# A change to a kernel

A Trainium2 kernel in raw Bass. Each change is traced through the code before it is run; then its result is given, and at the end why.

## The inputs

From the reference program:

~~~python
D_MODEL = 1024
BATCH = 1
SEQ = 1024
DEPTH = 1
N_META = 16
EPS = 1e-6
MLA_HEADS = 8
Q_LORA_RANK = 384
KV_LORA_RANK = 256
QK_NOPE_DIM = 128
QK_ROPE_DIM = 64
V_HEAD_DIM = 128
MLA_WIDTH = MLA_HEADS * V_HEAD_DIM
ROPE_THETA = 10000.0
Q_BLOCK = 128
HGRN_KEY_DIM = 128
HGRN_HEADS = D_MODEL // HGRN_KEY_DIM
HGRN_VAL_DIM = D_MODEL // HGRN_HEADS
HGRN_K_WIDTH = HGRN_HEADS * HGRN_KEY_DIM
HGRN_V_WIDTH = HGRN_HEADS * HGRN_VAL_DIM
CHUNK = 64
SUB_CHUNK = 16
N_SUB = CHUNK // SUB_CHUNK
HGRN_PAD = CHUNK - N_META
D_FF = -(-8 * D_MODEL // (3 * 256)) * 256
IN_SIZES = [Q_LORA_RANK, KV_LORA_RANK, QK_ROPE_DIM,
            HGRN_K_WIDTH, HGRN_K_WIDTH, HGRN_K_WIDTH, HGRN_V_WIDTH, HGRN_V_WIDTH,
            D_MODEL, D_MODEL]
IN_WIDTH = int(sum(IN_SIZES))
IN_SPLIT = [int(v) for v in np.cumsum(IN_SIZES)[:-1]]
kernel_name = "hybrid_mla_hgrn2_gated_encoder"
_drawn_inputs = setup_inputs
def setup_inputs(seed: int = 0) -> dict:
    key = jax.random.key(seed)
    ks = jax.random.split(key, 20)
    f32 = jnp.float32
    nrm = lambda k, shape, fan_in: jax.random.normal(k, shape, f32) * fan_in ** -0.5
    gain = lambda k, shape: 1.0 + 0.02 * jax.random.normal(k, shape, f32)
    return {
        "x": jax.random.normal(ks[0], (BATCH, SEQ, D_MODEL), f32),
        "meta_tokens": jax.random.normal(ks[1], (N_META, D_MODEL), f32),
        "g_mix_pre": gain(ks[2], (DEPTH, D_MODEL)),
        "w_in": nrm(ks[3], (DEPTH, D_MODEL, IN_WIDTH), D_MODEL),
        "g_cq": gain(ks[4], (DEPTH, Q_LORA_RANK)),
        "g_ckv": gain(ks[5], (DEPTH, KV_LORA_RANK)),
        "w_uq": nrm(ks[6], (DEPTH, Q_LORA_RANK, MLA_HEADS * (QK_NOPE_DIM + QK_ROPE_DIM)), Q_LORA_RANK),
        "w_ukv": nrm(ks[7], (DEPTH, KV_LORA_RANK, MLA_HEADS * (QK_NOPE_DIM + V_HEAD_DIM)), KV_LORA_RANK),
        "lb_logits": 0.1 * jax.random.normal(ks[8], (DEPTH + 1, 2, HGRN_K_WIDTH), f32),
        "g_hgrn": gain(ks[9], (DEPTH, HGRN_VAL_DIM)),
        "w_o": nrm(ks[10], (DEPTH, D_MODEL, D_MODEL), D_MODEL),
        "g_mix_post": gain(ks[11], (DEPTH, D_MODEL)),
        "g_ffn_pre": gain(ks[12], (DEPTH, D_MODEL)),
        "w_gate": nrm(ks[13], (DEPTH, D_MODEL, D_FF), D_MODEL),
        "w_up": nrm(ks[14], (DEPTH, D_MODEL, D_FF), D_MODEL),
        "w_down": nrm(ks[15], (DEPTH, D_FF, D_MODEL), D_FF),
        "g_ffn_post": gain(ks[16], (DEPTH, D_MODEL)),
    }
def setup_inputs(seed=0):
    import zlib
    import numpy as np
    out = dict(_drawn_inputs(seed))
    spreads = {}
    factors = {'meta_tokens': 2.798,
     'g_cq': 8.0,
     'g_ckv': 8.0,
     'lb_logits': 22.475,
     'g_hgrn': 25.128,
     'g_mix_post': 3.428,
     'g_ffn_pre': 3.474,
     'g_ffn_post': 17.473}
    for name, (base, spread) in spreads.items():
        noise = np.random.default_rng([zlib.crc32(name.encode()), seed]).standard_normal(out[name].shape)
        drawn = base * np.exp(spread * noise) if base else spread * noise
        out[name] = __import__('jax').numpy.asarray(drawn.astype(out[name].dtype))
    for name, factor in factors.items():
        out[name] = (out[name] * factor).astype(out[name].dtype)
    return out
~~~

## The kernel

This version passes the check below. Parts that the changes do not touch are left out, as marked.

~~~python
from contextlib import ExitStack
import numpy as np
import concourse.bass as bass
from concourse import mybir
F32 = mybir.dt.float32
F32R = mybir.dt.float32r
U32 = mybir.dt.uint32
ACT = mybir.ActivationFunctionType
ALU = mybir.AluOpType
AX = mybir.AxisListType
P = 128
D = 1024
SEQ = 1024
META = 16
L = SEQ + META
EPS = 1e-6
KT = D // P
HEADS = 8
# ... lines 19 to 22 left out
FT = D_FF // P
# ... lines 24 to 27 left out
HALF = 512
# ... lines 29 to 33 left out
class At:
    def __init__(self, base, j=None, step=1):
        self.base, self.j, self.step = base, j, step
    def count(self, per, k, lag=0):
        n = (self.base - lag) * per + k
        return n if self.j is None else self.j * (per * self.step) + n
    def index(self):
        return self.base if self.j is None else self.j * self.step + self.base
class Signal:
    def __init__(self, sem, per):
        self.sem, self.per = sem, per
    def wait(self, eng, at, k, lag=0):
        n = at.count(self.per, k, lag)
        if at.j is None and n <= 0:
            return
        assert at.j is not None or n > 0
        eng.wait_ge(self.sem, n)
# ... lines 51 to 56 left out
        self.raw, self.hi, self.lo = (sb(f"w_{n}", [P, 2 * KT * P], dt)
                                      for n, dt in (("raw", F32), ("hi", F32R), ("lo", F32R)))
        self.sem_in = [Signal(t.sem(f"w_in{i}"), 3 * 16) for i in range(2)]
        self.hi_done, self.lo_done = Signal(t.sem("w_hi_done"), 6), Signal(t.sem("w_lo_done"), 6)
# ... lines 61 to 70 left out
def normalize_and_values(nc, t, hn_hi, hn_lo, weights):
    with ExitStack() as c:
        def sb(name, shape, dt=F32):
            return c.enter_context(nc.sbuf_tensor(name, shape, dt))
        X = sb("X", [P, KT, L])
        square = [t.raw[:, i * L:(i + 1) * L] for i in range(2)]
        square_sum, rs = t.raw[:, 2 * L:3 * L], t.raw[:, 3 * L:4 * L]
# ... lines 78 to 85 left out
        bank = [c.enter_context(nc.psum_tensor(f"n_bank{i}", [P, HALF], F32)) for i in range(BANKS)]
        sem = t.sem
        consts_in, lb_in = sem("consts_in"), sem("lb_in")
        x_in = [sem(f"x_in{k}") for k in range(KT)]
# ... lines 90 to 205 left out
                def weight_lo(part):
                    i = part % 2
                    pool.wait_ge(vw_hi_done, part + 1)
                    pool.tensor_tensor(vw_lo[i], vw_raw[i], vw_hi[i].bitcast(F32), ALU.subtract
                                       ).then_inc(vw_lo_done, 1)
# ... lines 211 to 251 left out
FWD, BWD = 0, 1
# ... lines 253 to 256 left out
        self.after = [sum(len(x) for x in chunks[:s + 1]) for s in range(6)]
# ... lines 258 to 287 left out
def hgrn_heads(nc, t, hn_hi, hn_lo, weights):
    with ExitStack() as c:
        def sb(name, shape, dt=F32):
            return c.enter_context(nc.sbuf_tensor(name, shape, dt))
        w_raw, w_hi, w_lo, w_in, w_hi_done, w_lo_done = weights.of_blocks()
# ... lines 293 to 297 left out
        q, gate = sb("q", [P, SEQ]), sb("gate", [P, SEQ])
# ... lines 299 to 307 left out
        square = sb("o_square", [P, HALF])
        rs = square
        r = sb("r", [P, HALF])
        waited = sb("waited", [P, 1])
        bank = [c.enter_context(nc.psum_tensor(f"h_bank{i}", [P, HALF], F32)) for i in range(8)]
        ends_bank, in_bank, o_bank, u_bank = bank[4:8]
        def signal(name, per):
            return Signal(t.sem(name), per)
# ... lines 316 to 318 left out
        key_done, q_done, gate_done, sums_done = (signal("key_done", 2), signal("q_done", 1),
                                                  signal("gate_done", 2), signal("sums_done", 2))
# ... lines 321 to 325 left out
        o_done, o_squared, o_summed = signal("o_done", 2), signal("o_squared", 2), signal("o_summed", 2)
# ... lines 327 to 342 left out
        def place(dd, name, g=0):
# ... lines 344 to 437 left out
                def weight_hi(p, s):
                    w_in[s % 2].wait(act, p, 16 * (s // 2 + 1))
                    proj_done.wait(act, p, projections(p).after[s - 2] if s >= 2 else 0)
                    act.copy(w_hi[s % 2][:], w_raw[s % 2][:]).then_inc(w_hi_done.sem, 1)
# ... lines 442 to 604 left out
                def weight_lo(p, s):
                    w_hi_done.wait(dve, p, s + 1)
                    dve.tensor_tensor(w_lo[s % 2][:], w_raw[s % 2][:], w_hi[s % 2][:].bitcast(F32),
                                      ALU.subtract).then_inc(w_lo_done.sem, 1)
# ... lines 609 to 722 left out
def dram_head(x, i):
    return x[bass.ds(i, 1)].rearrange("a p n -> (a p) n")
# ... lines 725 to 727 left out
class Latents:
    def __init__(self, t, weights, memory, semaphores):
        def sb(name, shape, dt=F32):
# ... lines 731 to 736 stand in the diff
        self.table = sb("rope_table", [P, L])
        self.weights = (*(x[0] for x in weights.blocks()),
                        signal("aw_in", 16), signal("aw_hi_done", 1), signal("aw_lo_done", 1))
def latents(nc, t, lat):
    with ExitStack() as c:
        def sb(name, shape, dt=F32):
            return c.enter_context(nc.sbuf_tensor(name, shape, dt))
        w_raw = [sb(f"lw_raw{i}", [P, KVT, HALF]) for i in range(2)]
        w_hi = [sb(f"lw_hi{i}", [P, KVT, HALF], F32R) for i in range(2)]
        w_lo = [sb(f"lw_lo{i}", [P, KVT, HALF], F32R) for i in range(2)]
        aw_raw, aw_hi, aw_lo, aw_in, aw_hi_done, aw_lo_done = lat.weights
        TILES = [("ckv", 0), ("ckv", 1), ("cq", 0), ("cq", 1), ("cq", 2)]
# ... lines 749 to 751 left out
        square = {x: sb(f"l_square_{x[0]}{x[1]}", [P, width[x[0]]]) for x in TILES}
        rs = {n: sb(f"rs_{n}", [P, width[n]]) for n in ("ckv", "cq")}
        hi, lo = ({n: lat.parts[n, x] for n in ("ckv", "cq")} for x in ("hi", "lo"))
        turned = sb("kr_turned", [P, L])
        stage = [sb(f"mv_stage{i}", [P, HALF]) for i in range(2)]
        bank = [c.enter_context(nc.psum_tensor(f"l_bank{i}", [P, HALF], F32)) for i in range(8)]
        sum_banks = {"cq": bank[3:5], "ckv": bank[5:8]}
        sem = t.sem
        w_in, table_in = [sem(f"lw_in{i}") for i in range(2)], sem("table_in")
        w_hi_done, w_lo_done = sem("lw_hi_done"), sem("lw_lo_done")
# ... lines 762 to 770 left out
        with nc.Block() as block:
# ... lines 772 to 798 left out
                def weight_hi(b):
                    act.wait_ge(w_in[b], 16)
                    act.copy(w_hi[b][:], w_raw[b][:]).then_inc(w_hi_done, 1)
# ... lines 802 to 862 left out
            def _(pe):
# ... lines 864 to 877 left out
                for u, (half, tile) in enumerate(units):
# ... lines 879 to 883 left out
                    for k in range(KVT):
                        last = three(pe, bank[5 + u % 3][:], hi["ckv"][:, k, cols], lo["ckv"][:, k, cols],
                                     w_hi[half][:, k, :], w_lo[half][:, k, :], k == 0, k == KVT - 1)
                    last.then_inc(v_done, 1)
def attention_heads(nc, t, weights, lat, used):
# ... lines 889 to 894 stand in the diff
        table = lat.table
        w_raw, w_hi, w_lo, w_in, w_hi_done, w_lo_done = lat.weights
        q_nope = {(x, i): sb(f"q_nope_{x}{i}", [P, HALF], F32R) for x in both_parts for i in range(2)}
# ... lines 898 to 901 left out
        TILES, QS = TT + 1, HALF // P
# ... lines 903 to 910 left out
        sums, sums_tail, inv = ([sb(f"{n}{i}", [P, QS]) for i in range(2)] for n in ("sums", "sums_tail", "inv"))
        minus_scale = sb("minus_scale", [P, 1])
        RING = 3
# ... lines 914 to 920 stand in the diff
        first, second = s_bank[0][:, 0:HALF], s_bank[0][:, HALF:2 * HALF]
        PIECES = [("k", 2 * QT, KVT, ckv, a, w, out) for (a, w), out in zip(CHUNKS3, (first, second, tail_bank[:]))]
# ... lines 923 to 925 left out
        NP_ = len(PIECES)
        OF_SEGMENT = (range(5), range(5, 7))
        BY_ACT = [i for i, piece in enumerate(PIECES) if not piece[0].startswith("rope")]
        def signal(name, per):
            return Signal(t.sem(name), per)
        cleared = t.sem("attention_cleared")
        v_in, v_hi_done, v_lo_done = signal("av_in", 32), signal("av_hi_done", 1), signal("av_lo_done", 1)
        piece_done, piece_hi, piece_read = (signal("a_piece", NP_), signal("a_piece_hi", len(BY_ACT)),
                                            signal("a_read", NP_))
# ... lines 935 to 937 left out
        exp_done, sum_done, inv_done, p_done = (signal(n, 2 * QS) for n in ("exp_done", "sum_done", "inv_done",
                                                                            "p_done"))
# ... lines 940 to 946 stand in the diff
            with eng.Fori(0, HEADS // 2 - 1) as j:
                both(At(2, j, 2), At(1, j, 2))
# ... lines 949 to 954 left out
        with nc.Block() as block:
            @block.sync
            def _(sp):
                for s in used:
                    sp.sem_clear(s)
                def both(p, h):
# ... lines 961 to 969 left out
                    if h is not None:
                        hh = h.index()
                        for i in range(2):
# ... lines 973 to 975 left out
                            sp.dma_start(rec[i][:], dram_head(t.d_r, hh)[:, cols]).then_inc(gate_in[i].sem, 16)
                    if p is not None:
                        w_hi_done.wait(sp, p, 1)
# ... lines 979 to 991 stand in the diff
# ... lines 992 to 1004 left out
                    pool.tensor_tensor(v["lo", par][:], v_raw, v["hi", par][:].bitcast(F32), ALU.subtract
                                       ).then_inc(v_lo_done.sem, 1)
                def both(p, h):
                    for which, (cur, nxt) in enumerate(segments(p, h)):
                        if p is not None:
                            if which == 0:
                                values(p)
                            else:
                                weights(p, 2)
                        if cur is not None:
# ... lines 1015 to 1021 stand in the diff
            def _(act):
                def weights(at, k):
# ... lines 1024 to 1032 left out
                        act.copy(k_nope["hi", par][:, a:a + w], src[:, 0:w]).then_inc(piece_hi.sem, 1)
# ... lines 1034 to 1037 left out
                    act.copy(q_nope["hi", half][:], src).then_inc(piece_hi.sem, 1)
                def fold_high(p, half):
                    fold_done.wait(act, p, half + 1)
                    act.copy(q_rope["hi", half][:], o_bank[:]).then_inc(fold_hi.sem, 1)
# ... lines 1042 to 1045 left out
                    act.copy(v["hi", par][:], v_raw).then_inc(v_hi_done.sem, 1)
# ... lines 1047 to 1056 left out
                def high(cur, k):
                    h, i = cur
                    e = i * TILES + k
                    turn_done.wait(act, h, e + 1)
# ... lines 1061 to 1067 stand in the diff
                                piece(p, i)
# ... lines 1069 to 1073 left out
                    for j in range(QS):
# ... lines 1075 to 1080 left out
                        if j == 1 and p is not None:
                            if which == 0:
# ... lines 1083 to 1088 stand in the diff
                iterations(act, both)
            @block.vector
            def _(dve):
# ... lines 1092 to 1097 left out
                        dve.tensor_tensor(k_nope["lo", par][:, a:a + w], src[:, 0:w],
                                          k_nope["hi", par][:, a:a + w].bitcast(F32),
                                          ALU.subtract).then_inc(piece_read.sem, 1)
# ... lines 1101 to 1103 left out
                        dve.tensor_tensor(q_nope["lo", half][:], src, q_nope["hi", half][:].bitcast(F32),
                                          ALU.subtract).then_inc(piece_read.sem, 1)
# ... lines 1106 to 1112 left out
                    dve.tensor_tensor(q_rope["lo", half][0:ROPE, :], o_bank[0:ROPE, :],
                                      q_rope["hi", half][0:ROPE, :].bitcast(F32), ALU.subtract
                                      ).then_inc(fold_lo.sem, 1)
# ... lines 1116 to 1144 left out
                def low(cur, k):
                    h, i = cur
                    p_hi.wait(dve, h, i * TILES + k + 1)
# ... lines 1148 to 1154 stand in the diff
                    if cur is not None:
# ... lines 1156 to 1159 left out
                    for j in range(QS):
# ... lines 1161 to 1164 left out
                        if nxt is not None:
                            find_shift(nxt, j)
# ... lines 1167 to 1178 stand in the diff
                        segment(cur, nxt, p, which)
                iterations(dve, both)
            @block.tensor
            def _(pe):
# ... lines 1183 to 1250 left out
                def multiply(cur, k, p=None):
                    h, i = cur
                    par = h.base % 2
                    if k == 0:
                        v_lo_done.wait(pe, h, 1)
                        gated.wait(pe, h, i)
                        if p is not None:
                            fold_lo.wait(pe, p, i + 1)
                    p_lo.wait(pe, h, i * TILES + k + 1)
                    three(pe, o_bank[:], v["hi", par][:, k, :], v["lo", par][:, k, :],
                          turned_hi[k % RING][:], turned_lo[k % RING][:], k == 0,
                          k == TILES - 1).then_inc(pv_done.sem, 1)
                def segment(cur, nxt, p, which):
# ... lines 1264 to 1283 left out
                    if cur is not None:
                        multiply(cur, TILES - 1)
                def both(p, h):
# ... lines 1287 to 1293 stand in the diff
        def shared(*tensors):
            with ExitStack() as place:
# ... lines 1296 to 1332 stand in the diff
        o_scaled, h_done, h_squared, h_added, h_summed, h_rs = (
            sem(n) for n in ("out_scaled", "h_done", "h_squared", "h_added", "h_summed", "h_rs"))
        n_done, n_hi, n_lo, h_out, h_zeroed = sem("n_done"), sem("n_hi"), sem("n_lo"), sem("h_out"), sem("h_zeroed")
        def signal(name, per):
            return Signal(sem(name), per)
        gate_done, up_done, sig_done, silu_done, prod_done, hid_hi, hid_lo = (
            signal(n, 1) for n in ("ffn_gate_done", "ffn_up_done", "ffn_sig_done", "ffn_silu_done",
                                   "ffn_prod_done", "hidden_hi_done", "hidden_lo_done"))
# ... lines 1341 to 1343 left out
        f_scaled, out_added, stored = sem("f_scaled"), sem("result_added"), sem("result_stored")
# ... lines 1345 to 1382 left out
        with nc.Block() as block:
            @block.sync
            def _(sp):
# ... lines 1386 to 1406 left out
                def load_out(b):
                    if b > 2:
                        sp.wait_ge(w_hi_done, b - 2)
                        sp.wait_ge(w_lo_done, b - 2)
                    sp.dma_start(w_raw[b % 2][:], t.d["w_out"][b % KT]).then_inc(w_in[b % 2], 16)
# ... lines 1412 to 1426 stand in the diff
                    load_out(b)
# ... lines 1428 to 1453 left out
            def _(pool):
                def add_square(e):
                    m = e % KT
                    if m == 0:
                        return
                    pool.wait_ge(o_squared, e + 1)
                    if m == 1 and e > KT:
# ... lines 1461 to 1476 stand in the diff
            def _(act):
                def weight_hi(per, at, s, k):
                    act.wait_ge(w_in[k % 2], landed(per, at, s, k))
                    act.copy(w_hi[k % 2][:], w_raw[k % 2][:]).then_inc(w_hi_done, 1)
                def feed(s):
                    def tile(at, beside):
                        up_done.wait(act, at, 1, lag=1)
                        weight_hi(2, at, s, 1)
                        gate_done.wait(act, at, 1)
                        prod_done.wait(act, at, 1, lag=1)
                        act.activation(silu[:], gate_bank[:], ACT.Sigmoid).then_inc(sig_done.sem, 1)
                        weight_hi(2, at, s, 2)
                        beside()
                        prod_done.wait(act, at, 1)
                        act.copy(hidden["hi"][:, bass.ds(at.index() - s * FT, 1), :],
                                 prod[:].unsqueeze(1)).then_inc(hid_hi.sem, 1)
                    return tile
# ... lines 1494 to 1520 left out
                def weight_hi_out(b):
                    act.wait_ge(w_in[b % 2], 16 * ((b + 1) // 2))
                    if b >= 2:
                        act.wait_ge(o_done, b - 1)
                    act.copy(w_hi[b % 2][:], w_raw[b % 2][:]).then_inc(w_hi_done, 1)
# ... lines 1526 to 1532 left out
                def o_inverse_rms(s):
# ... lines 1534 to 1545 stand in the diff
                    act.copy(h[s][:, m, :], bank[b % 2][:]).then_inc(o_copied, 1)
                    if b >= 2:
                        before = b - 2
                        act.wait_ge(o_added, before // KT * (KT - 1) + max(before % KT, 1))
                    act.activation(square[b % 2][:], bank[b % 2][:], ACT.Square).then_inc(o_squared, 1)
                def square_h(m):
                    act.wait_ge(h_done, m + 1)
                    act.activation(h_square[0][m], h[0][:, m, :], ACT.Square).then_inc(h_squared, 1)
                def normed_hi(m):
                    act.wait_ge(n_done, m + 1)
                    act.copy(acts[0]["hi"][:, m, :], normed[m % 2]).then_inc(n_hi, 1)
                def square_h_step(i, pair):
                    act.wait_ge(h_done, pair.count(2, KT + i + 1))
                    act.wait_ge(h_added, pair.count(2, KT + i - 1))
                    src = h[1][:, bass.ds(pair.index() * 2 + i, 1), :]
                    act.activation(h_square[1][i].unsqueeze(1), src, ACT.Square).then_inc(h_squared, 1)
                def normed_hi_step(i, pair):
                    act.wait_ge(n_done, pair.count(2, KT + i + 1))
# ... lines 1564 to 1596 stand in the diff
                act.wait_ge(out_added, KT)
# ... lines 1598 to 1601 left out
            def _(dve):
# ... lines 1603 to 1614 left out
                        dve.tensor_tensor(hidden["lo"][:, f, :], prod[:].unsqueeze(1),
                                          hidden["hi"][:, f, :].bitcast(F32), ALU.subtract
                                          ).then_inc(hid_lo.sem, 1)
# ... lines 1618 to 1623 left out
                def finish(i, pair):
# ... lines 1625 to 1628 left out
                    dve.scalar_tensor_tensor(out=y[:, m, :], in0=y[:, m, :], scalar=gain, in1=rs[:].unsqueeze(1),
                                             op0=ALU.mult, op1=ALU.mult).then_inc(f_scaled, 1)
                    dve.wait_ge(f_scaled, pair.count(2, i + 1))
# ... lines 1632 to 1642 stand in the diff
                                             ).then_inc(o_scaled, 1)
                    dve.wait_ge(o_scaled, e)
                    dve.tensor_tensor(h[s][:, m, :], h[s][:, m, :], x_res[:, m, :], ALU.add).then_inc(h_done, 1)
                def add_square(src):
                    dve.tensor_tensor(h_sum[:], h_sum[:], src, ALU.add).then_inc(h_added, 1)
# ... lines 1648 to 1651 left out
                    dve.tensor_tensor(acts[s]["lo"][:, m, :], normed[i].unsqueeze(1),
                                      acts[s]["hi"][:, m, :].bitcast(F32), ALU.subtract).then_inc(n_lo, 1)
# ... lines 1654 to 1676 left out
                def clear_h_sum(s):
                    if s:
                        dve.wait_ge(h_summed, s)
                    dve.memset(h_sum[:], 0.0).then_inc(h_zeroed, 1)
                    dve.wait_ge(h_zeroed, s + 1)
                def weight_lo_out(b):
# ... lines 1683 to 1695 stand in the diff
                    residual(0, slice(m, m + 1), t.gain("mix_post", m), m + 1)
# ... lines 1697 to 1707 left out
                for m in range(KT + 1):
                    if m < KT:
                        if m >= 2:
                            dve.wait_ge(n_lo, m - 1)
                        normalize(0, m % 2, slice(m, m + 1), t.gain("ffn_pre", m))
# ... lines 1713 to 1724 stand in the diff
                pairs(dve, 0, pair)
# ... lines 1726 to 1728 left out
                tiles(dve, 1, feed(1), ("one", nothing), ("one", clear_sum), ("over", finish))
# ... lines 1730 to 1732 left out
                for m in range(KT + 1):
                    if m < KT:
                        dve.scalar_tensor_tensor(out=y[:, m, :], in0=y[:, m, :], scalar=t.gain("ffn_post", m),
                                                 in1=rs[:], op0=ALU.mult, op1=ALU.mult).then_inc(f_scaled, 1)
                    if m and m - 1 not in BY_POOL:
# ... lines 1738 to 1746 stand in the diff
                def feed(s):
# ... lines 1748 to 1754 stand in the diff
                        beside()
                    return tile
# ... lines 1757 to 1776 left out
                def project(b, between=(None, None)):
                    s = b // KT
                    if b:
                        pe.wait_ge(w_lo_done, b)
# ... lines 1781 to 1788 stand in the diff
                            between[1]()
                    last.then_inc(o_done, 1)
                def add_up_o(s):
# ... lines 1792 to 1798 stand in the diff
                        pe.wait_ge(h_rs, 2)
                    pe.matmul(h_sum_bank[:], t.const("ones"), h_sum[:], start=True, stop=True).then_inc(h_summed, 1)
# ... lines 1801 to 1810 stand in the diff
                pairs(pe, 1, down(1))
# ... lines 1812 to 1815 left out
    def sem(self, name):
        handle = self.sems.enter_context(self.nc.semaphore(name))
        self.taken.append(handle)
        return handle
# ... lines 1820 to 1822 left out
    def const(self, name):
        i = [n for n, _ in CONSTS].index(name)
        return self.consts[:, i * P:(i + 1) * P]
# ... lines 1826 to 1844 left out
def bass_hybrid_encoder_layer(nc, d, out):
    with ExitStack() as ctx:
        early = ExitStack()
        t = Shared(nc, early)
# ... lines 1849 to 1855 stand in the diff
        t.d_r = nc.dram_tensor("hgrn_out", (HEADS, P, SEQ), F32, kind="Internal").ap()
        t.consts = ctx.enter_context(nc.sbuf_tensor("consts", [P, N_CONSTS], F32))
# ... lines 1858 to 1861 left out
        weights = Weights(t, lambda name, shape, dt: ctx.enter_context(nc.sbuf_tensor(name, shape, dt)))
        with nc.sbuf_tensor("raw", [P, 6 * L], F32) as raw:
            t.raw = raw
            with nc.sbuf_tensor("hn_hi", [P, KT, L], F32R) as hn_hi, nc.sbuf_tensor("hn_lo", [P, KT, L], F32R) as hn_lo:
                normalize_and_values(nc, t, hn_hi, hn_lo, weights)
                hgrn_heads(nc, t, hn_hi, hn_lo, weights)
            with ExitStack() as of_attention:
# ... lines 1869 to 1877 stand in the diff
# ... lines 1878 to 1884 left out
    at = np.cumsum([0, Q_RANK, KV_RANK, ROPE] + [D] * 7)
# ... lines 1886 to 1902 left out
    tiles = lambda m, n, k: np.stack([moving_last(np.asarray(m)[:, i * P:(i + 1) * P], k, P) for i in range(n)])
# ... lines 1904 to 1913 left out
        np.full((P, 1), EPS, np.float32)], axis=1)
# ... lines 1915 to 1927 left out
~~~

## The check

Each version is built for the chip and then run in the instruction-level simulator with its race detector on. The run must end, and the outputs must be finite and agree with the reference within bounds. A version can fail by a data race, a semaphore race, a deadlock, NaN or inf, wrong values, a read of memory that it has not written, or a refusal by the build. The simulator fills memory that was never written with NaN and refuses most reads of bytes that still belong to an earlier tile. The race detector takes semaphore waits and drains, with what follows from them, as order. Queue order serves between TensorE's matmuls and transposes, except in the row-tile case below; on another engine it does not order a compute instruction's write after an earlier compute instruction's read, whatever the distance. It also counts as data races, when nothing orders them, two engines on one PSUM bank and 32-partition quadrant, reads included; two matmuls from different row tiles of one tiling mode into one bank and quadrant; and two Pool instructions in which different Q7 cores both read or both write the same 16 partitions, the cores being counted from each operand's start partition. A wait on an engine's compute instruction covers its earlier compute instructions. Most reads of SBUF or PSUM bytes last written under another tensor's name are refused, padding included.

## Change 1, to the kernel above

~~~diff
--- before.py
+++ after.py
@@ -731,6 +731,10 @@
             return memory.enter_context(t.nc.sbuf_tensor(name, shape, dt))
         def signal(name, per):
             return Signal(semaphores.enter_context(t.nc.semaphore(name)), per)
+        self.mixed_first = sb("mixed_first", [P, KT, HALF])
+        with ExitStack() as place:
+            self.mixed_parts = {x: place.enter_context(t.nc.sbuf_tensor(f"mixed_first_{x}", [P, KT, HALF], F32R))
+                                for x in ("hi", "lo")}
         self.parts = {(n, x): sb(f"{n}_{x}", [P, k, w], F32R)
                       for n, k, w in (("cq", QT, SEQ), ("ckv", KVT, LK)) for x in ("hi", "lo")}
         self.kr = sb("kr_pair", [P, L], F32R)
@@ -889,6 +893,7 @@
     with ExitStack() as c:
         def sb(name, shape, dt=F32):
             return c.enter_context(nc.sbuf_tensor(name, shape, dt))
+        mixed_second = sb("mixed_second", [P, HALF])
         both_parts = ("hi", "lo")
         cq, ckv = ({x: lat.parts[n, x] for x in both_parts} for n in ("cq", "ckv"))
         kr = lat.kr
@@ -914,7 +919,8 @@
         turned_hi = [sb(f"prob_hi{i}", [P, HALF], F32R) for i in range(RING)]
         turned_lo = [sb(f"prob_lo{i}", [P, HALF], F32R) for i in range(RING)]
         rec = [sb(f"rec{i}", [P, HALF]) for i in range(2)]
-        mixed = [sb(f"mixed{i}", [P, HALF]) for i in range(2)]
+        def mixed(h, i):
+            return mixed_second[:].unsqueeze(1) if i else lat.mixed_first[:, bass.ds(h.index(), 1), :]
         s_bank = [c.enter_context(nc.psum_tensor(f"a_scores{i}", [P, 2 * HALF], F32)) for i in range(2)]
         bank = [c.enter_context(nc.psum_tensor(f"a_bank{i}", [P, HALF], F32)) for i in range(4)]
         tail_bank, turn_bank, o_bank = bank[0], bank[1:3], bank[3]
@@ -940,7 +946,8 @@
         turn_done, p_hi, p_lo, pv_done = (signal(n, 2 * TILES) for n in ("turn_done", "p_hi", "p_lo", "pv_done"))
         gated, mix_done = signal("gated", 2), signal("mix_done", 2)
         gate_in = [signal(f"gate_in{i}", 32) for i in range(2)]
-        mixed_out = [signal(f"mixed_out{i}", 16) for i in range(2)]
+        mixed_out = signal("mixed_out", 16)
+        first_hi, first_lo = t.sem("mixed_first_hi"), t.sem("mixed_first_lo")
         def iterations(eng, both):
             both(At(0), None)
             both(At(1), At(0))
@@ -979,13 +986,9 @@
                         w_lo_done.wait(sp, p, 1)
                         sp.dma_start(w_raw[:], dram_block(t.d["w_head"], p.index() + 1)).then_inc(w_in.sem, 16)
                     if h is not None:
-                        for i in range(2):
-                            mix_done.wait(sp, h, i + 1)
-                            sp.dma_start(dram_head(t.d_mixed, hh)[:, i * HALF:(i + 1) * HALF],
-                                         mixed[i][:]).then_inc(mixed_out[i].sem, 16)
+                        mix_done.wait(sp, h, 2)
+                        sp.dma_start(dram_head(t.d_mixed, hh), mixed_second[:]).then_inc(mixed_out.sem, 16)
                 iterations(sp, both)
-                for i in range(2):
-                    sp.wait_ge(mixed_out[i].sem, 16 * HEADS)
             @block.gpsimd
             def _(pool):
                 pool.memset(minus_scale[:], -SM_SCALE).then_inc(cleared, 1)
@@ -1015,7 +1018,7 @@
                             x, i = cur
                             gated.wait(pool, x, i + 1)
                             gate_in[i].wait(pool, x, 32)
-                            pool.tensor_tensor(mixed[i][:], mixed[i][:], rec[i][:], ALU.add
+                            pool.tensor_tensor(mixed(x, i), mixed(x, i), rec[i][:].unsqueeze(1), ALU.add
                                                ).then_inc(mix_done.sem, 1)
                 iterations(pool, both)
             @block.scalar
@@ -1061,7 +1064,13 @@
                     pv_done.wait(act, h, e + 1 - RING)
                     act.copy(turned_hi[k % RING][:], turn_bank[k % 2][:]).then_inc(p_hi.sem, 1)
                 act.preload_act_table_set("natural_log_exp_and_others")
+                def split_high(k):
+                    if k == 0:
+                        piece_done.wait(act, At(HEADS - 1), NP_)
+                    mix_done.wait(act, At(k), 1)
+                    act.copy(lat.mixed_parts["hi"][:, k, :], lat.mixed_first[:, k, :]).then_inc(first_hi, 1)
                 def segment(cur, nxt, p, which):
+                    last = p is None
                     if p is not None:
                         for i in OF_SEGMENT[which]:
                             if i in BY_ACT:
@@ -1083,6 +1092,8 @@
                                 values(p)
                             else:
                                 weights(p, 2)
+                        if last:
+                            split_high(which * QS + j)
                 def both(p, h):
                     for which, (cur, nxt) in enumerate(segments(p, h)):
                         segment(cur, nxt, p, which)
@@ -1148,7 +1159,12 @@
                     dve.tensor_tensor(turned_lo[k % RING][:], turn_bank[k % 2][:],
                                       turned_hi[k % RING][:].bitcast(F32), ALU.subtract
                                       ).then_inc(p_lo.sem, 1)
+                def split_low(k):
+                    dve.wait_ge(first_hi, k + 1)
+                    dve.tensor_tensor(lat.mixed_parts["lo"][:, k, :], lat.mixed_first[:, k, :],
+                                      lat.mixed_parts["hi"][:, k, :].bitcast(F32), ALU.subtract).then_inc(first_lo, 1)
                 def segment(cur, nxt, p, which):
+                    last = p is None
                     if p is not None:
                         for i in OF_SEGMENT[which]:
                             piece(p, i)
@@ -1167,12 +1183,16 @@
                             normalize(nxt, j)
                         if cur is not None and 2 * j + 3 < TILES:
                             low(cur, 2 * j + 3)
+                        if last:
+                            split_low(which * QS + j)
                     if cur is not None:
                         h, i = cur
                         pv_done.wait(dve, h, (i + 1) * TILES)
                         gate_in[i].wait(dve, h, 32)
-                        mixed_out[i].wait(dve, h, 16, lag=1)
-                        dve.tensor_tensor(mixed[i][:], o_bank[:], gate[i][:], ALU.mult).then_inc(gated.sem, 1)
+                        if i:
+                            mixed_out.wait(dve, h, 16, lag=1)
+                        dve.tensor_tensor(mixed(h, i), o_bank[:].unsqueeze(1), gate[i][:].unsqueeze(1), ALU.mult
+                                          ).then_inc(gated.sem, 1)
                 dve.wait_ge(cleared, 4)
                 def both(p, h):
                     for which, (cur, nxt) in enumerate(segments(p, h)):
@@ -1287,7 +1307,8 @@
                     for which, (cur, nxt) in enumerate(segments(p, h)):
                         segment(cur, nxt, p, which)
                 iterations(pe, both)
-def output_and_ffn(nc, t, weights):
+    return mixed_out.sem
+def output_and_ffn(nc, t, weights, mixed_first, mixed_out):
     with ExitStack() as c:
         def sb(name, shape, dt=F32):
             return c.enter_context(nc.sbuf_tensor(name, shape, dt))
@@ -1296,37 +1317,41 @@
                 return [place.enter_context(nc.sbuf_tensor(n, shape, dt)) for n, shape, dt in tensors]
         both_parts = ("hi", "lo")
         h2_last, = shared(("h2_second", [P, KT, HALF], F32))
-        acts = [{x: sb(f"ffn_in{i}_{x}", [P, KT, HALF], F32R) for x in both_parts} for i in range(2)]
+        ffn_in = {(0, "hi"): sb("ffn_in0_hi", [P, KT, HALF], F32R)}
         w_raw, w_hi, w_lo = weights.blocks()
         square = [sb(f"f_square{i}", [P, HALF]) for i in range(2)]
-        rs = sb("f_rs", [P, HALF])
-        mixed_hi2, first_squares, x_res, mixed_lo2, h_first, squares, _, normed, rs2 = shared(
+        rs, silu = sb("f_rs", [P, HALF]), sb("silu", [P, HALF])
+        sb("of_raw", [P, 6 * L - KT * HALF - 4 * HALF])
+        y = sb("ffn_out", [P, KT, HALF])
+        for i, x in ((1, "hi"), (1, "lo"), (0, "lo")):
+            ffn_in[i, x] = sb(f"ffn_in{i}_{x}", [P, KT, HALF], F32R)
+        acts = [{x: ffn_in[i, x] for x in both_parts} for i in range(2)]
+        mixed_hi2, first_squares, x_res, mixed_lo2, h_first, squares, y_sum, normed, rs2 = shared(
             ("mixed_second_hi", [P, KT, HALF], F32R), ("h_squares", [P, FT - 2 * KT, HALF], F32),
             ("x_res", [P, KT, HALF], F32), ("mixed_second_lo", [P, KT, HALF], F32R),
             ("h_first", [P, KT, HALF], F32), ("h_squares_ring", [P, 2, HALF], F32),
-            ("unused", [P, FT - 2 * KT - 5, HALF], F32), ("normed", [P, 2, HALF], F32), ("f_rs2", [P, HALF], F32))
+            ("out_sum", [P, FT - 2 * KT - 5, HALF], F32), ("normed", [P, 2, HALF], F32), ("f_rs2", [P, HALF], F32))
         hidden = {x: sb(f"hidden_{x}", [P, FT, HALF], F32R) for x in both_parts}
-        y = sb("ffn_out", [P, KT, HALF])
-        silu, prod, sq_sum = sb("silu", [P, HALF]), sb("prod", [P, HALF]), sb("square_sum", [P, HALF])
+        prod, sq_sum = sb("prod", [P, HALF]), sb("square_sum", [P, HALF])
         h2 = square
         bank = [c.enter_context(nc.psum_tensor(f"f_bank{i}", [P, HALF], F32)) for i in range(8)]
         gate_bank, up_bank, y_bank, sum_bank = bank[4], bank[5], bank[6:8], bank[2]
-        mixed = [acts[1], {"hi": mixed_hi2, "lo": mixed_lo2}]
+        mixed = [mixed_first, {"hi": mixed_hi2, "lo": mixed_lo2}]
         h = [h_first[:], y[:]]
         x_res, rs2 = x_res[:], rs2[:]
-        mixed_raw = [y[:], x_res]
-        MIXED_LOADS = [(0, 0, 2), (0, 2, 2), (0, 4, 4), (1, 0, 4), (1, 4, 4)]
+        mixed_raw = x_res
+        MP_ = KT // 2
         ring = [squares[:, i, :] for i in range(2)]
         h_square = {0: [first_squares[:, m, :] for m in range(FT - 2 * KT)] + ring, 1: ring}
         normed = [normed[:, i, :] for i in range(2)]
-        y_sum, h_sum = silu, sq_sum
+        y_sum, h_sum = y_sum[:, 0, :], sq_sum
         out_sum_bank, h_sum_bank = bank[2], bank[3]
         sem = t.sem
         w_in = [sem(f"fw_in{i}") for i in range(2)]
         w_hi_done, w_lo_done = sem("fw_hi_done"), sem("fw_lo_done")
         OUT_BLOCKS = 2 * KT
         FFN_BLOCKS = 2 * FT + 3 * KT
-        m_in = [sem(f"m_in{i}") for i in range(len(MIXED_LOADS))]
+        m_in = [sem(f"m_in{i}") for i in range(2)]
         x_in, m_hi, m_lo = sem("xres_in"), sem("m_hi"), sem("m_lo")
         o_done, o_copied, o_squared, o_added, o_summed, o_rs = (
             sem(f"out_{n}") for n in ("done", "copied", "squared", "added", "summed", "rs"))
@@ -1412,15 +1437,17 @@
                 def store_h(s):
                     sp.wait_ge(h_done, KT * (s + 1))
                     sp.dma_start(t.d_h2[:, :, s * HALF:(s + 1) * HALF], h[s]).then_inc(h_out, 16)
-                for i, (half, first, n) in enumerate(MIXED_LOADS):
-                    src = t.d_mixed[first:first + n, :, half * HALF:(half + 1) * HALF].rearrange("k p n -> p k n")
-                    sp.dma_start(mixed_raw[half][:, first:first + n, :], src).then_inc(m_in[i], 16)
-                    if i < 2:
-                        load_out(i + 1)
-                sp.wait_ge(m_hi, 2 * KT)
-                sp.wait_ge(m_lo, 2 * KT)
-                sp.dma_start(x_res, t.d["x"][:, :, 0:HALF]).then_inc(x_in, 16)
-                for b in range(3, OUT_BLOCKS):
+                load_out(1)
+                load_out(2)
+                sp.wait_ge(mixed_out, 16 * HEADS)
+                for i in range(2):
+                    src = t.d_mixed[i * MP_:(i + 1) * MP_].rearrange("k p n -> p k n")
+                    sp.dma_start(mixed_raw[:, i * MP_:(i + 1) * MP_, :], src).then_inc(m_in[i], 16)
+                    load_out(i + 3)
+                for b in range(5, OUT_BLOCKS):
+                    if b == 6:
+                        sp.wait_ge(m_lo, KT)
+                        sp.dma_start(x_res, t.d["x"][:, :, 0:HALF]).then_inc(x_in, 16)
                     if b == OUT_BLOCKS - 2:
                         store_h(0)
                         sp.dma_start(x_res, t.d["x"][:, :, HALF:SEQ]).then_inc(x_in, 16)
@@ -1461,16 +1488,21 @@
                         pool.wait_ge(o_summed, 1)
                     if m > 1:
                         pool.wait_ge(o_added, e // KT * (KT - 1) + m - 1)
-                    pool.tensor_tensor(y_sum[:], (square[(e - 1) % 2] if m == 1 else y_sum)[:], square[e % 2][:],
+                    pool.tensor_tensor(y_sum, square[(e - 1) % 2][:] if m == 1 else y_sum, square[e % 2][:],
                                        ALU.add).then_inc(o_added, 1)
-                for e in range(OUT_BLOCKS):
+                def weight_lo(count, i):
+                    pool.wait_ge(w_hi_done, count)
+                    pool.tensor_tensor(w_lo[i][:], w_raw[i][:], w_hi[i][:].bitcast(F32),
+                                       ALU.subtract).then_inc(w_lo_done, 1)
+                for e in range(OUT_BLOCKS - 1):
                     add_square(e)
                 pool.wait_ge(w_lo_done, OUT_BLOCKS - 1)
-                with pool.Fori(0, FFN_BLOCKS) as j:
+                weight_lo(OUT_BLOCKS, 0)
+                add_square(OUT_BLOCKS - 1)
+                weight_lo(OUT_BLOCKS + 1, 1)
+                with pool.Fori(0, FFN_BLOCKS - 1) as j:
                     for i in range(2):
-                        pool.wait_ge(w_hi_done, 2 * j + (OUT_BLOCKS + i))
-                        pool.tensor_tensor(w_lo[i][:], w_raw[i][:], w_hi[i][:].bitcast(F32),
-                                           ALU.subtract).then_inc(w_lo_done, 1)
+                        weight_lo(2 * j + (OUT_BLOCKS + 2 + i), i)
                 for m in BY_POOL:
                     add_last(pool, "pool", m)
             @block.scalar
@@ -1534,12 +1566,9 @@
                     inverse_rms_of(rs[:], out_sum_bank, o_summed, o_scaled, o_rs, s)
                 def h_inverse_rms(s):
                     inverse_rms_of(rs2, h_sum_bank, h_summed, n_done, h_rs, s)
-                def mixed_hi(q):
-                    half, k = q // KT, q % KT
-                    for i, (of_half, first, n) in enumerate(MIXED_LOADS):
-                        if of_half == half and first <= k < first + n:
-                            act.wait_ge(m_in[i], 16)
-                    act.copy(mixed[half]["hi"][:, k, :], mixed_raw[half][:, k, :]).then_inc(m_hi, 1)
+                def mixed_hi(k):
+                    act.wait_ge(m_in[k // MP_], 16)
+                    act.copy(mixed_hi2[:, k, :], mixed_raw[:, k, :]).then_inc(m_hi, 1)
                 def projected(b):
                     s, m = b // KT, b % KT
                     act.wait_ge(o_done, b + 1)
@@ -1564,33 +1593,40 @@
                     act.copy(acts[1]["hi"][:, bass.ds(pair.index() * 2 + i, 1), :], normed[i].unsqueeze(1)
                              ).then_inc(n_hi, 1)
                 act.preload_act_table_set("natural_log_exp_and_others")
-                for q in range(3):
-                    mixed_hi(q)
                 weight_hi_out(1)
-                for q in range(3, 2 * KT):
-                    mixed_hi(q)
                 beside = {0: [lambda m=m: square_h(m) for m in (0, 1)],
                           1: [lambda m=m: square_h(m) for m in (2, 3, 4, 5)],
-                          2: [lambda m=m: square_h(m) for m in (6, 7)], 3: [lambda: h_inverse_rms(0)],
-                          4: [lambda m=m: normed_hi(m) for m in (0, 1, 2)],
-                          5: [lambda m=m: normed_hi(m) for m in (3, 4, 5)],
-                          6: [lambda m=m: normed_hi(m) for m in (6, 7)]}
-                for b in range(OUT_BLOCKS):
-                    if 2 <= b + 1 < OUT_BLOCKS:
+                          2: [lambda m=m: square_h(m) for m in (6, 7)], 4: [lambda: h_inverse_rms(0)]}
+                for b in range(KT + 5):
+                    if b:
                         weight_hi_out(b + 1)
-                    elif b + 1 == OUT_BLOCKS:
-                        act.wait_ge(o_done, b)
-                        weight_hi(2, At(0), 0, 0)
                     if b == KT:
                         o_inverse_rms(0)
                     projected(b)
+                    if b in (2, 4):
+                        for k in range(MP_):
+                            mixed_hi((b - 2) // 2 * MP_ + k)
                     if b >= KT:
                         for step in beside.get(b - KT, []):
                             step()
+                weight_hi_out(KT + 6)
+                normed_hi(0)
+                normed_hi(1)
+                weight_hi_out(KT + 7)
+                normed_hi(2)
+                projected(KT + 5)
+                normed_hi(3)
+                normed_hi(4)
+                projected(KT + 6)
+                act.wait_ge(o_done, KT + 7)
+                weight_hi(2, At(0), 0, 0)
+                for m in range(5, KT):
+                    normed_hi(m)
+                projected(KT + 7)
                 act.wait_ge(h_out, 16)
                 act.wait_ge(o_done, OUT_BLOCKS)
-                tiles(act, 0, feed(0), ("one", lambda: o_inverse_rms(1)), ("over", square_h_step), ("one", nothing),
-                      ("one", lambda: h_inverse_rms(1)), ("over", normed_hi_step))
+                tiles(act, 0, feed(0), ("one", nothing), ("one", lambda: o_inverse_rms(1)), ("over", square_h_step),
+                      ("one", nothing), ("one", lambda: h_inverse_rms(1)), ("over", normed_hi_step))
                 act.wait_ge(h_out, 32)
                 pairs(act, 0, down(0))
                 tiles(act, 1, feed(1), ("one", nothing), ("one", lambda: inverse_rms(0)))
@@ -1632,11 +1668,10 @@
                     dve.wait_ge(h2_in[i], pair.count(16, 16))
                     dve.tensor_tensor(y[:, m, :], y[:, m, :], h2[i][:].unsqueeze(1), ALU.add
                                       ).then_inc(out_added, 1)
-                def mixed_lo(q):
-                    dve.wait_ge(m_hi, q + 1)
-                    dve.tensor_tensor(mixed[q // KT]["lo"][:, q % KT, :], mixed_raw[q // KT][:, q % KT, :],
-                                      mixed[q // KT]["hi"][:, q % KT, :].bitcast(F32), ALU.subtract
-                                      ).then_inc(m_lo, 1)
+                def mixed_lo(k):
+                    dve.wait_ge(m_hi, k + 1)
+                    dve.tensor_tensor(mixed_lo2[:, k, :], mixed_raw[:, k, :], mixed_hi2[:, k, :].bitcast(F32),
+                                      ALU.subtract).then_inc(m_lo, 1)
                 def residual(s, m, gain, e):
                     dve.scalar_tensor_tensor(out=h[s][:, m, :], in0=h[s][:, m, :], scalar=gain,
                                              in1=rs[:].unsqueeze(1), op0=ALU.mult, op1=ALU.mult
@@ -1683,13 +1718,13 @@
                     dve.wait_ge(w_hi_done, b)
                     dve.tensor_tensor(w_lo[b % 2][:], w_raw[b % 2][:], w_hi[b % 2][:].bitcast(F32),
                                       ALU.subtract).then_inc(w_lo_done, 1)
-                for q in range(2 * KT):
-                    mixed_lo(q)
-                    if q == 2:
-                        weight_lo_out(1)
+                weight_lo_out(1)
                 clear_h_sum(0)
                 for b in range(2, KT + 2):
                     weight_lo_out(b)
+                    if b in (3, 5):
+                        for k in range(MP_):
+                            mixed_lo((b - 3) // 2 * MP_ + k)
                 dve.wait_ge(o_rs, 2)
                 dve.wait_ge(x_in, 16)
                 for m in range(KT):
@@ -1713,12 +1748,12 @@
                     if m:
                         dve.wait_ge(n_hi, m)
                         normed_lo(0, (m - 1) % 2, slice(m - 1, m))
-                    if m in (3, 6):
-                        weight_lo_out(KT + 6 + (m == 6))
+                    if m in (0, 3):
+                        weight_lo_out(KT + 6 + (m == 3))
                 clear_h_sum(1)
                 dve.wait_ge(h_out, 16)
-                tiles(dve, 0, feed(0), ("one", nothing), ("over", residual_step), ("one", last_square),
-                      ("one", nothing), ("over", normalize_step))
+                tiles(dve, 0, feed(0), ("one", nothing), ("one", nothing), ("over", residual_step),
+                      ("one", last_square), ("one", nothing), ("over", normalize_step))
                 dve.wait_ge(h_summed, 2)
                 dve.memset(sq_sum[:], 0.0).then_inc(zeroed, 1)
                 dve.wait_ge(zeroed, 1)
@@ -1738,9 +1773,11 @@
                         add_last(dve, "dve", m - 1)
             @block.tensor
             def _(pe):
-                def multiply(out, slot, x, tile, first, last):
+                def multiply(out, slot, x, tile, first, last, by_lo=False):
                     n = len(tile)
                     for k in range(n):
+                        if by_lo:
+                            pe.wait_ge(n_lo, k + 1)
                         ins = three(pe, out[:], w_hi[slot][:, k, :], w_lo[slot][:, k, :], x["hi"][:, tile[k], :],
                                     x["lo"][:, tile[k], :], first and k == 0, last and k == n - 1)
                     return ins
@@ -1748,7 +1785,8 @@
                     def tile(at, beside):
                         pe.wait_ge(w_lo_done, up_to(2, at, s, 0))
                         silu_done.wait(pe, at, 1, lag=1)
-                        multiply(gate_bank, 0, acts[s], range(KT), True, True).then_inc(gate_done.sem, 1)
+                        multiply(gate_bank, 0, acts[s], range(KT), True, True,
+                                 at.j is None and at.base == 0).then_inc(gate_done.sem, 1)
                         pe.wait_ge(w_lo_done, up_to(2, at, s, 1))
                         prod_done.wait(pe, at, 1, lag=1)
                         multiply(up_bank, 1, acts[s], range(KT), True, True).then_inc(up_done.sem, 1)
@@ -1781,8 +1819,8 @@
                     if b >= 2:
                         pe.wait_ge(o_squared, b - 1)
                     for k in range(KT):
-                        if b % KT == 0:
-                            pe.wait_ge(m_lo, s * KT + k + 1)
+                        if b == KT:
+                            pe.wait_ge(m_lo, k + 1)
                         last = three(pe, bank[b % 2][:], w_hi[b % 2][:, k, :], w_lo[b % 2][:, k, :],
                                      mixed[s]["hi"][:, k, :], mixed[s]["lo"][:, k, :], k == 0, k == KT - 1)
                         if k == between[0]:
@@ -1792,7 +1830,7 @@
                     pe.wait_ge(o_added, (KT - 1) * (s + 1))
                     if s:
                         pe.wait_ge(o_rs, 2)
-                    pe.matmul(out_sum_bank[:], t.const("ones"), y_sum[:], start=True, stop=True).then_inc(o_summed, 1)
+                    pe.matmul(out_sum_bank[:], t.const("ones"), y_sum, start=True, stop=True).then_inc(o_summed, 1)
                 def add_up_h(s):
                     pe.wait_ge(h_added, KT * (s + 1))
                     if s:
@@ -1801,10 +1839,9 @@
                 for m in range(KT):
                     project(m)
                 for m in range(KT):
-                    project(KT + m, {0: (4, lambda: add_up_o(0)), 4: (0, lambda: add_up_h(0))}.get(m, (None, None)))
-                pe.wait_ge(n_lo, KT)
-                add_up_o(1)
-                tiles(pe, 0, feed(0), *[("one", nothing)] * (KT + 1), ("one", lambda: add_up_h(1)))
+                    project(KT + m, {0: (4, lambda: add_up_o(0)), 4: (6, lambda: add_up_h(0))}.get(m, (None, None)))
+                tiles(pe, 0, feed(0), ("one", lambda: add_up_o(1)), *[("one", nothing)] * (KT + 1),
+                      ("one", lambda: add_up_h(1)))
                 pairs(pe, 0, down(0))
                 pe.wait_ge(n_lo, 2 * KT)
                 tiles(pe, 1, feed(1), ("one", lambda: add_up(0)))
@@ -1849,7 +1886,7 @@
         t.d = d
         t.d_v = nc.dram_tensor("values", (P, TT + 1, D), F32, kind="Internal").ap()
         t.d_mv = nc.dram_tensor("attention_values", (P, TT + 1, D), F32, kind="Internal").ap()
-        t.d_mixed = nc.dram_tensor("mixed", (HEADS, P, SEQ), F32, kind="Internal").ap()
+        t.d_mixed = nc.dram_tensor("mixed", (HEADS, P, HALF), F32, kind="Internal").ap()
         t.d_h2 = nc.dram_tensor("h2", (P, KT, SEQ), F32, kind="Internal").ap()
         t.out = out
         t.d_ga = nc.dram_tensor("gate_out", (HEADS, P, SEQ), F32, kind="Internal").ap()
@@ -1869,9 +1906,9 @@
                 lat = Latents(t, weights, of_attention, ctx)
                 latents(nc, t, lat)
                 used, t.sems = list(t.taken), ctx
-                attention_heads(nc, t, weights, lat, used)
+                mixed_out = attention_heads(nc, t, weights, lat, used)
         early.close()
-        output_and_ffn(nc, t, weights)
+        output_and_ffn(nc, t, weights, lat.mixed_parts, mixed_out)
 def columns(v, n):
     return np.asarray(v).reshape(n, P).T
 def moving_last(w, n, m):
~~~

### Trace

1. The hunks in order.
 - Latents: adds `mixed_first` (16 KiB), and `mixed_parts` hi/lo opened and closed before `parts`.
 - attention_heads: adds `mixed_second`, `mixed(h, i)`, one `mixed_out`, and `first_hi`/`first_lo`. The store covers half 1 only, the SP's end wait goes, and ACT `split_high` and DVE `split_low` are added in the last iteration.
 - output_and_ffn: new SBUF order, `y_sum` in the old "unused" slot, and mixed loads for half 1 only.
 - Orders of SP, Pool, ACT, DVE and PE change. `d_mixed` shrinks to HALF, and parts and semaphore are passed on.

2. Who owns the bytes of `mixed_parts`? Offsets are from R, the start of `raw` (6*1040*4 = 24960 B). `mixed_first` is 24960..41344, hi 41344..57728, lo 57728..74112. `cq_hi` and `cq_lo` take 24576 B from 41344, then comes `ckv_hi`, so hi lies on cq, and lo on cq_lo and the first 8192 B of ckv_hi. Do PE reads of cq/ckv remain? `split_high(0)` waits `piece_done` At(7), NP_, which is 8*NP_, every piece of every head. DVE writes lo after `first_hi`, which follows that wait. Later reads use the new names. Closed.

3. Is each source finished? `mix_done.wait(act, At(k), 1)` gives 1, 3, ..., 15. For k=7, 15 needs `gated` of head 7 half 0, which DVE issues at the end of segment 0, while k=7 is in segment 1. For k=0..3 in segment 0, at most 7 is needed, long met. DVE's `split_low` follows `low(cur, 2j+2)` and, for j < 3, `low(cur, 2j+3)`, which already wait on ACT for the same trip, so it adds only a wait for `split_high(k)`, whose inputs are older. No cycle appears in the printed lines.

4. `mixed_second` is reused per head. DVE waits `mixed_out` with lag 1: none for head 0, 16 for head 1, 112 for head 7. The store follows `mix_done` 2h+2, hence Pool's add. `mixed_first` gets one slot per head. The unsqueezed shapes [P,1,HALF] agree on both sides, and Pool touches only SBUF. `rec` reloads keep a wait at least as late as before, since both halves are now waited on before the store.

5. The last store may be in flight when the block ends. What overwrites its source? After parts (24576 + 16640 if LK = L, or 18432 if 1152), `kr_pair` and `rope_table`, `mixed_second` starts at 90880 or 92672. In the FFN: ffn_in0_hi 0..16384, squares to 20480, rs and silu to 24576. `of_raw` has 6240-4096-2048 = 96 elements, 384 B, to 24960. y runs to 41344, acts[1] hi to 57728, lo to 74112, acts[0] lo to 90496. `mixed_second_hi` is 90496..106880 and covers either place. It is written by `mixed_hi` after `m_in`, whose DMA follows `sp.wait_ge(mixed_out, 16 * HEADS)`. The same wait orders the DRAM reads. Closed.

6. acts[1] hi/lo coincide exactly with `mixed_parts`. Their first FFN write is `normed_hi_step`, after all eight first-half projections. PE reads `mixed_parts` with no `m_lo`; the Block's end between them orders this, as it must for weight block 0, which `project(0)` also reads without a wait.

7. Space. FFN grows by exactly the 384 B filler. FFN private bytes: 65536 acts + 4096 + 4096 + 384 + 16384 + 90112 hidden + 4096 = 184704. Weights add 24576, giving 209280 before consts. The 208 KiB of the Trainium skill's SBUF page is 212992 B. N_CONSTS is left out, so the total cannot be formed; neither can attention's, which grows by 14336 B.

8. Projection start. SP: loads 1, 2, mixed half a, load 3, half b, load 4, load 5, then `m_lo` >= 8 before the x load and load 6. ACT does mixed_hi 0..3 after projected(2) and 4..7 after projected(4). DVE does mixed_lo 0..3 after weight_lo_out(3) and 4..7 after weight_lo_out(5). Could load 6 be needed for them? weight_hi_out(5) and load 5 precede, and projected(4) needs only w_lo 4. No cycle. The x load overwrites `mixed_raw` after `m_lo` 8, which carries `m_hi` 8 with it.

9. The tail of the out blocks. ACT: hi(14), normed 0, 1, hi(15), normed 2, projected(13), normed 3, 4, projected(14), hi of block 16, normed 5..7, projected(15). DVE: normalize(0), lo(14), normalize(1), normed_lo(0), ..., lo(15) at m=3. hi(15) needs o_done 14, and project(13) needs w_lo 13 and o_squared 12: met. normed_hi(3) needs n_done 4, given before lo(15). project(15) needs w_lo 15 and o_squared 14 from projected(13). Each wait points backwards.

10. `add_up_h(0)` moves to k == 6 of project(12), and ACT's inverse follows projected(12). The squares come from ACT at blocks 8..10, earlier than both. DVE's unseen lines only get more time.

11. Pool: `weight_lo(16, 0)` waits w_hi_done 16. ACT's `o_done` 15 wait protects slot 0 after project(14). add_square(15) waits o_squared 16, then count 17 takes slot 1. The loop covers 18 + 2j + i for 67 trips, to 151, as before: 16 + 2*68 - 1 = 151. PE's up multiply of tile 0 needs w_lo 17 and `add_up_o(1)` needs o_added 14, both reachable.

12. The removed `n_lo` KT wait is replaced by n_lo k+1 inside the first gate multiply. The up multiply comes behind all eight. Operand parts are complete before each read.

13. The tile schedule shifts by one: residual 2..9, last square 10, normalize 12..19. Shared slots in hidden lo: ring f=16, 17, out_sum 18, normed 19, 20, rs2 21. Is normed[0] read when f=19 is written at tile 19? Its last use is m=6 at tile 18, and m=7 uses normed[1], overwritten at tile 20. The hid_lo write follows hid_hi, which follows ACT's `beside()` and prod_done. That covers both ACT's read and DVE's earlier read. rs2 is last read at 19. x_res lies on hidden hi f=14..21, and residual reads end at tile 9. This is tight but holds; normalize_step's body is left out, and no flush follows it in the tile list.

14. `y_sum` no longer shares silu, so silu of tile 0 may be written before PE's add_up_o(1). Pool's next-half rewrite still waits o_summed 1. hidden lo f=18 comes long after.

15. No fault is established. The riskiest new access is the final `mixed_second` store left in flight, closed by `sp.wait_ge(mixed_out, 16 * HEADS)` ahead of `m_in`. The remaining doubt is space and the hidden step bodies. The forecast is a pass.

Verdict before the run: it passes the check (chance of passing: 82 in 100).

### Result

The version passed the check. It also gave the right result on a Trainium2 chip.

## Why change 1 passed

A near version failed with a data race:

~~~text
RaceCondition: Single-core race (core 0)
WRITE(silu) without proper synchronization with prior op WRITE(silu) which is Pool instruction #76, but this WRITE is only synchronized with Pool instructions through #75.
Prior Instruction I-8836 :  PL TensorTensor wait:S[out_added]>=13 out=[dt.float32@silu_set:[[512, 128], [1, 512]]] in=[dt.float32@silu_set:[[512, 128], [1, 512]], dt.float32@f_square1_set:[[512, 128], [1, 512]]] op=AluOpType.add  update:S[out_added]++1
[cut]
~~~

From that version to this one:

~~~diff
--- before.py
+++ after.py
@@ -1327,9 +1327,9 @@
             ffn_in[i, x] = sb(f"ffn_in{i}_{x}", [P, KT, HALF], F32R)
         acts = [{x: ffn_in[i, x] for x in both_parts} for i in range(2)]
-        mixed_hi2, first_squares, x_res, mixed_lo2, h_first, squares, _, normed, rs2 = shared(
+        mixed_hi2, first_squares, x_res, mixed_lo2, h_first, squares, y_sum, normed, rs2 = shared(
             ("mixed_second_hi", [P, KT, HALF], F32R), ("h_squares", [P, FT - 2 * KT, HALF], F32),
             ("x_res", [P, KT, HALF], F32), ("mixed_second_lo", [P, KT, HALF], F32R),
             ("h_first", [P, KT, HALF], F32), ("h_squares_ring", [P, 2, HALF], F32),
-            ("unused", [P, FT - 2 * KT - 5, HALF], F32), ("normed", [P, 2, HALF], F32), ("f_rs2", [P, HALF], F32))
+            ("out_sum", [P, FT - 2 * KT - 5, HALF], F32), ("normed", [P, 2, HALF], F32), ("f_rs2", [P, HALF], F32))
         hidden = {x: sb(f"hidden_{x}", [P, FT, HALF], F32R) for x in both_parts}
         prod, sq_sum = sb("prod", [P, HALF]), sb("square_sum", [P, HALF])
@@ -1345,5 +1345,5 @@
         h_square = {0: [first_squares[:, m, :] for m in range(FT - 2 * KT)] + ring, 1: ring}
         normed = [normed[:, i, :] for i in range(2)]
-        y_sum, h_sum = silu, sq_sum
+        y_sum, h_sum = y_sum[:, 0, :], sq_sum
         out_sum_bank, h_sum_bank = bank[2], bank[3]
         sem = t.sem
@@ -1489,5 +1489,5 @@
                     if m > 1:
                         pool.wait_ge(o_added, e // KT * (KT - 1) + m - 1)
-                    pool.tensor_tensor(y_sum[:], (square[(e - 1) % 2] if m == 1 else y_sum)[:], square[e % 2][:],
+                    pool.tensor_tensor(y_sum, square[(e - 1) % 2][:] if m == 1 else y_sum, square[e % 2][:],
                                        ALU.add).then_inc(o_added, 1)
                 def weight_lo(count, i):
@@ -1831,5 +1831,5 @@
                     if s:
                         pe.wait_ge(o_rs, 2)
-                    pe.matmul(out_sum_bank[:], t.const("ones"), y_sum[:], start=True, stop=True).then_inc(o_summed, 1)
+                    pe.matmul(out_sum_bank[:], t.const("ones"), y_sum, start=True, stop=True).then_inc(o_summed, 1)
                 def add_up_h(s):
                     pe.wait_ge(h_added, KT * (s + 1))
~~~

The tightest place is the last squared-sum add. The change moves `add_up_o(1)` from before the FFN tiles to beside tile 0 on PE. Before the change, `y_sum, h_sum = silu, sq_sum` was safe: PE waited `o_added` 14 and read `y_sum` before the first gate matmul, so `gate_done` carried both to ACT's Sigmoid into `silu`.

The near version kept that alias. Its message names the Pool add waiting `S[out_added]>=13`. With e = 15, m = 7, the wait is 7 + 7 - 1 = 13, so this is `add_square(OUT_BLOCKS - 1)`. The racing write is likely the Sigmoid of tile 0 (the message does not name it). Its `gate_done` follows `w_lo_done` 16, given by `weight_lo(OUT_BLOCKS, 0)`, the Pool instruction just before: order through #75, not #76.

Here `y_sum[:, 0, :]` is the `out_sum` slot (22 - 16 - 5 = 1 block) on hidden lo f = 18. PE's read waits for 14 adds; its `o_summed` feeds `o_inverse_rms(1)` on ACT at tile 1, well before ACT's `hid_hi` for tile 18 lets DVE write there. The wait inside `inverse_rms_of` is in left-out lines.

The rule is from the message and the stated check: unordered writes to the same bytes on different engines race.

The trace in hindsight. The forecast was right. Step 14 decided it: `y_sum` leaving `silu` lets tile 0's Sigmoid run ahead of Pool's last add and PE's sum. It closed the new slot only with "long after", naming no wait; the `o_summed` chain is what orders it. Step 15 ranked the in-flight `mixed_second` store as riskiest; that store is ordered by `sp.wait_ge(mixed_out, 16 * HEADS)`, but the near failure was elsewhere. The recount gives 384, 184704, 209280, 14336 and 151 again. Steps 7, 10 and 13 rested on left-out lines: the space total, the DVE lines and `normalize_step`. The pass settles the build's space and the simulator's ordering; the correct chip run adds a right result there.

To carry over. When a reduction is moved past the first use of a buffer that its input shares, check that the buffer's next writer still waits for the last add and the read, not merely for an earlier instruction of the same engine.
